# A change to a kernel

A Trainium2 kernel in raw Bass. Each change is traced through the code before it is run; then its result is given, and at the end why.

## The inputs

From the reference program:

~~~python
D_MODEL = 1024
BATCH = 1
SEQ = 256
DEPTH = 2
D_MIX = D_MODEL
CONV_W = D_MIX // 4
CONV_K = 31
POOL_W = D_MIX // 4
POOL_WINDOWS = (2, 4, 8, 16)
POOL_G = 4
POOL_GW = POOL_W // POOL_G
HEAD_DIM = 64
ATTN_W = D_MIX // 2
N_HEADS = ATTN_W // HEAD_DIM
IDX_HEADS = 4
IDX_DIM = 64
TOPK_MAX = 256
Q_BLOCK = 128
ROPE_THETA = 10000.0
PLE_DIM = 256
EPS = 1e-6
SPLITS = (CONV_W, CONV_W, CONV_W,
          POOL_W, POOL_W,
          ATTN_W, ATTN_W, ATTN_W, ATTN_W,
          IDX_HEADS * IDX_DIM, IDX_DIM, IDX_HEADS)
D_IN = 3 * CONV_W + 2 * POOL_W + 4 * ATTN_W + IDX_HEADS * IDX_DIM + IDX_DIM + IDX_HEADS
CTX_LEN = 256
GRID_W = 64
NEG_INF = -1e30
GLA_HEADS = 6
GLA_DK = 32
GLA_DV = 64
GLA_LOWRANK = 16
GLA_TAU = 16.0
GLA_CHUNK = 16
ROPE_BASE = 10000.0
SC_WIDTH = 256
SC_GROUPS = 4
NA_HEADS = 6
NA_DH = 64
NA_WIN_ROWS = 8
NA_WIN_COLS = 16
FFN_DIM = 2816
GLA_QK = GLA_HEADS * GLA_DK
GLA_V = GLA_HEADS * GLA_DV
NA_W = NA_HEADS * NA_DH
_drawn_inputs = setup_inputs
def setup_inputs(seed=0):
    out = dict(first_inputs(seed))
    for name, value in second_inputs(seed + 1).items():
        if name != "x":
            out[name + "_2"] = value
    return out
def setup_inputs(seed=0):
    import zlib
    import numpy as np
    out = dict(_drawn_inputs(seed))
    spreads = {}
    factors = {'conv_dw_b': 4.73,
     'conv_ln_b': 8.0,
     'conv_pw_b': 5.814,
     'pool_b': 6.271,
     'gla_wg2_fw_2': 2.916,
     'gla_bg_fw_2': 8.0,
     'gla_wg2_bw_2': 2.872,
     'gla_bg_bw_2': 8.0,
     'gla_norm_g_2': 6.386,
     'sc_conv_b_2': 8.0,
     'na_rpb_2': 64.0,
     'ffn_conv_b_2': 7.119,
     'norm_ffn_g_2': 2.962}
    for name, (base, spread) in spreads.items():
        noise = np.random.default_rng([zlib.crc32(name.encode()), seed]).standard_normal(out[name].shape)
        drawn = base * np.exp(spread * noise) if base else spread * noise
        out[name] = __import__('jax').numpy.asarray(drawn.astype(out[name].dtype))
    for name, factor in factors.items():
        out[name] = (out[name] * factor).astype(out[name].dtype)
    return out
~~~

## The kernel

This version passes the check below. Parts that the changes do not touch are left out, as marked.

~~~python
from contextlib import ExitStack
import numpy as np
import concourse.bass as bass
from concourse import mybir
F32 = mybir.dt.float32
F32R = mybir.dt.float32r
ALU = mybir.AluOpType
ACT = mybir.ActivationFunctionType
AX_X = mybir.AxisListType.X
P = 128
T = 256
TC = 512
TT = T // P
NTOK = TC // P
D = 1024
KS = D // P
DEPTH = 2
UNIT = 1024
EPS = 1e-6
# ... lines 20 to 46 left out
GH, GDK, GDV = 6, 32, 64
NAH = 6
FFN = 2816
FT = FFN // P
CH = 32
# ... lines 52 to 60 left out
def param_columns():
    cols, at = {}, 0
# ... lines 63 to 80 left out
ROW_TILES = 12
# ... lines 82 to 88 left out
RAW, SPL, AHEAD = 4, 3, 2
# ... lines 90 to 93 left out
    def add(ws, unsplit=False):
# ... lines 95 to 135 left out
def layout(names):
    out, at = {}, 0
# ... lines 138 to 145 left out
def build(nc, ws, prm, crep, cc, c1, c2, xt, ptin, mat1, wgp, nab, out):
    with ExitStack() as ctx:
        sems = {}
        def S(name):
            if name not in sems:
                sems[name] = ctx.enter_context(nc.semaphore(name))
            return sems[name]
        def sb(stack, name, shape, dt=F32):
            return stack.enter_context(nc.sbuf_tensor(name, shape, dt))
        X = sb(ctx, "X", [P, KS, TC])
        NHI = sb(ctx, "NHI", [P, KS, TC], F32R)
        NLO = sb(ctx, "NLO", [P, KS, TC], F32R)
        RAWB = sb(ctx, "RAWB", [P, RAW, UNIT])
        WHI = sb(ctx, "WHI", [P, SPL, UNIT], F32R)
        WLO = sb(ctx, "WLO", [P, SPL, UNIT], F32R)
        CST = sb(ctx, "CST", [P, NCC])
        PRM = sb(ctx, "PRM", [P, NPC])
        MOD = sb(ctx, "MOD", [P, DEPTH, 48, 2])
        GM = sb(ctx, "GM", [P, KS, 2])
        CV2 = sb(ctx, "CV2", [P, KS, 40])
# ... lines 166 to 171 stand in the diff
        def prm_col(name, i=0, n=1):
            a = PC[name] + i
            return PRM[:, a:a + n]
# ... lines 175 to 245 left out
        TB2 = sb(st, "TB2", [P, KS, TC])
# ... lines 247 to 255 left out
        bank = [ctx.enter_context(nc.psum_tensor(f"bank{i}", [P, 512], F32)) for i in range(8)]
# ... lines 257 to 281 left out
        def keys(j, c, nt):
            if j == 0:
                at, w = CH * (c * (c + 1) // 2), CH * (c + 1)
            elif j == 1:
                at, w = 320 + (0, 128, 256, 320)[c], (128, 128, 64, 32)[c]
            else:
                at, w = 672 + c * P, P
# ... lines 289 to 300 left out
        def state(kind, j, h):
            if j == 2:
                at = 1536 + P * kind + GDV * (h - 4)
            else:
                at = (512 * j if kind < 2 else 1024 + T * j) + T * (kind % 2) + GDV * h
# ... lines 306 to 310 left out
            def nth(self, name, k=1):
                self.seen[name] = self.seen.get(name, 0) + k
                return self.seen[name]
# ... lines 314 to 321 left out
        def ends_pair(it, uc=False):
# ... lines 323 to 416 left out
        def _(pe):
            me = Side(pe, "pe")
            held, made = {}, {}
# ... lines 420 to 527 left out
            def first_values():
# ... lines 529 to 547 left out
                units = {}
# ... lines 549 to 564 left out
            def half_sums(c, sq):
                b, last = 4 + c, sq.shape[1] - 1
# ... lines 567 to 571 left out
                pe.wait_ge(S("sq_ready"), me.nth("sq_ready"))
# ... lines 573 to 577 left out
                ins.then_inc(S("ms_ready"), 1)
                read_by(b, "ms_eps")
            def half_spread(c):
                b = 4 + c
                pe.wait_ge(S("r_tok"), me.nth("r_tok"))
# ... lines 583 to 586 left out
                ins.then_inc(S("r_spread"), 1)
                if c == 1:
                    held[4] = held[5] = (S("t_ready"), me.nth("t_ready", 2 * KS))
            def last_tile_by_halves(slabs, rhs, sq, spread_at):
                units, b0 = [], me.next_tile()
                for c in range(2):
# ... lines 593 to 596 left out
                    for s in range(slabs):
# ... lines 598 to 608 left out
                        if c == 1 and s % 8 == 7 and s != slabs - 1:
                            ins.then_inc(S("unit_done"), 1)
                    ins.then_inc(S("lat_made" if c == 0 else "unit_done"), 1)
# ... lines 612 to 614 left out
            def pair_by_halves():
# ... lines 616 to 621 left out
                for i, (s, c) in enumerate(HALF_ORDER):
# ... lines 623 to 626 left out
                    given = ("l_split", "x_split")[c]
                    pe.wait_ge(S(given), me.nth(given))
                    w, at = slice(s * P, (s + 1) * P), slice(c * T, (c + 1) * T)
                    for b, (hi, lo) in tiles:
# ... lines 631 to 634 left out
                        if (s, c) == HALF_ORDER[-1]:
                            ins.then_inc(S("unit_done"), 1)
                for b, _ in tiles:
                    read_by(b, "up_freed")
            def values_by_halves():
                def part(u, c, done, between=None):
                    hi, lo = units[u]
                    given = ("l_split", "x_split")[c]
                    for i in range(4):
# ... lines 644 to 647 left out
                        if i in (0, 2) and u < 3 or i < 2 and u == 3:
                            pe.wait_ge(S(given), me.nth(given))
# ... lines 650 to 658 left out
                    if done:
                        ins.then_inc(S("unit_done"), 1)
                units = {}
# ... lines 662 to 681 left out
            def stats_behind(m, n, sq):
# ... lines 683 to 686 left out
                nt, last = n // P, sq.shape[1] - 1
                for k in (0, last):
                    if k == 0:
# ... lines 690 to 697 stand in the diff
                read_by(4, "ms_eps")
            def attention(items, score, p, pt_bank, out, uc=False, between=None):
                n = len(items)
# ... lines 701 to 722 left out
                                ins = nc.tensor.transpose(bank[b][:, c0 + k * P:c0 + (k + 1) * P], p[:, j % 3, e, k * P:(k + 1) * P], cst("ident"))
# ... lines 724 to 739 left out
            def gathered_sums(sq, done, freed):
                if 4 in held:
                    pe.wait_ge(*held[4])
                for k in range(2):
                    for t in range(TT):
                        ins = nc.tensor.matmul(bank[4][:, 0:TT], sq[:, k, t * P:(t + 1) * P], PICK[:, NTOK - 1 - t:NTOK - 1 - t + TT],
                                               start=(k == 0 and t == 0), stop=(k == 1 and t == TT - 1))
                ins.then_inc(S(done), 1)
                read_by(4, freed)
            def weighted_sums(s):
# ... lines 750 to 752 left out
                pe.wait_ge(S("sq_ready"), me.nth("sq_ready"))
                for k in (s, s + 1):
                    for t in range(TT):
                        ins = nc.tensor.matmul(bank[4][:, 0:2 * TT], Y1[:, k, t * P:(t + 1) * P],
                                               PICK2[:, k, 2 * (TT - 1 - t):2 * (2 * TT - 1 - t)],
                                               start=(k == 0 and t == 0), stop=(k == KS - 1 and t == TT - 1))
# ... lines 759 to 769 stand in the diff
                def beside_values1(u):
                    if u == 1 - l:
                        pe.wait_ge(S("sq_sum"), me.nth("sq_sum", KS // 2 - 1))
                        me.nth("sq_ready", KS // 2)
                        pe.wait_ge(S("ones_set"), 1)
                        gathered_sums(Y1, "ms_ready", "ms_eps")
                    if u == 2 - l:
                        pe.wait_ge(S("ld_cst"), 16)
                        spread_scales("r_tok", "r_spread")
# ... lines 779 to 878 left out
                def channel_mean(b, src, given, freed):
                    pe.wait_ge(S(given), me.nth(given))
# ... lines 881 to 896 left out
                def ple():
                    hi, lo = unit()
                    for j in range(4):
# ... lines 900 to 907 left out
                        ins.then_inc(S("unit_done" if j == 3 else "ple_ready"), 1)
# ... lines 909 to 965 left out
            for l in range(DEPTH):
                uc = l < DEPTH - 1
                n, rhs = (TC, x_all) if uc else (T, x_lat)
                seqs = 2 if uc else 1
# ... lines 970 to 1031 left out
                            ins = nc.tensor.transpose(bank[b][:, k * P:(k + 1) * P], KX[:, j, k * P:(k + 1) * P], cst("ident"))
# ... lines 1033 to 1204 left out
                attention(items2(uc), score2, L2, lambda e: (4 + e, 0), pv2, uc, end_of_gated)
# ... lines 1206 to 1208 left out
                ins.then_inc(S("unit_done"), 1)
                read_by(3, "wo_freed")
                for m in range(KS):
# ... lines 1212 to 1218 stand in the diff
                    fm(KS, n, rhs, "up_freed")
                for m in range(KS - 1 if uc else KS):
                    fm(FT, n, lambda s: (HHI[:, s, 0:n], HLO[:, s, 0:n]), "wo_freed", "hid_split" if m == 0 else None)
                if uc:
# ... lines 1223 to 1225 left out
            spread_scales("r_tok", "r_spread")
        @block.scalar
        def _(act):
            me = Side(act, "act")
            split = 0
            def A(out, in_, func=ACT.Copy, **kw):
                return nc.scalar.activation(out, in_, func, **kw)
            def split_to(n):
                nonlocal split
                while split < min(n, NW):
                    u, k, w = W_AT[split], SPLIT_NO[split], WIDTHS[split]
                    split += 1
                    if NATIVE[split - 1]:
                        continue
                    act.wait_ge(S(f"raw{u % RAW}"), 16 * (u // RAW + 1))
                    if k >= SPL:
                        act.wait_ge(S("unit_done"), SPLIT_W[k - SPL] + 1)
                    A(WHI[:, k % SPL, 0:w], RAWB[:, u % RAW, 0:w]).then_inc(S("hi_ready"), 1)
            def rest(n=1):
                for _ in range(n):
                    me.u += 1
                    split_to(me.u + AHEAD)
            def unit(n=1):
                rest(n)
                act.wait_ge(S("unit_done"), me.u)
            def made_values(j, n):
                if j < n - 1:
                    act.wait_ge(S("v_made"), me.nth("v_made"))
                else:
                    act.wait_ge(S("unit_done"), me.u)
            def shift_hi(l, n, shift, rests=()):
                for s in range(KS):
                    if s in rests:
                        rest()
                    for c in range(n // T):
                        w = slice(c * T, (c + 1) * T)
                        act.wait_ge(S("t_ready"), me.nth("t_ready"))
                        A(NHI[:, s, w], TB2[:, s, w], ACT.Identity, bias=MOD[:, l, shift + s, c:c + 1]).then_inc(S("xh_ready"), 1)
# ... lines 1264 to 1269 left out
                A(ROWS[:], bank[b][:]).then_inc(S("rows_copied"), 1)
            made_rows = [0]
# ... lines 1272 to 1282 stand in the diff
                    if i == sq_at:
                        act.wait_ge(S("wo_freed"), me.nth("wo_freed"))
                        A(sq[:, sq.shape[1] - 1, T:TC], X[:, KS - 1, T:TC], ACT.Square).then_inc(S("sq_ready"), 1)
                    if i in rests:
                        rest()
# ... lines 1288 to 1306 stand in the diff
                            act.wait_ge(S("sq_used"), 2 * summed[0] + (m - 5) // 2)
                        squares(n, sq, m - 3, min(m - 3, ring - 2))
                    if m >= KS:
                        act.wait_ge(S("wo_freed"), me.nth("wo_freed"))
                        if m == KS and m - 2 >= ring:
# ... lines 1312 to 1317 stand in the diff
                A(NHI[:, s, 0:T], X[:, s, 0:T], ACT.Identity, scale=prm_col(f"norm{l}", s)).then_inc(S("xh_ready"), 1)
            def split_hi(n, src, o, given, slabs=range(KS), first=0):
                for s in slabs:
                    act.wait_ge(S(given), me.nth(given))
                    A(NHI[:, first + s, o:o + n], src[:, s, 0:n]).then_inc(S("xh_ready"), 1)
            def softmax(items, lbuf, ptbuf, stb, scale, done, together, between=None):
                n = len(items)
                for i in range(n + 2):
                    if i < n:
                        k, nk = i % 3, items[i][2]
                        act.wait_ge(S("l_ready"), me.nth("l_ready"))
                        for e in range(2):
                            A(lbuf[:, k, e, 0:nk], lbuf[:, k, e, 0:nk], ACT.Exp, bias=stb[:, k, 1, e:e + 1], scale=scale,
# ... lines 1331 to 1333 left out
                    if i >= 2:
                        j = i - 2
                        nk = items[j][2]
                        if j >= 2:
                            act.wait_ge(S("pv_done"), me.nth("pv_done"))
                            done(items[j - 2])
# ... lines 1340 to 1345 left out
                                A(ptbuf[:, j % 2, e, 0:nk], bank[4 + e][:, 0:nk]).then_inc(S("pt_freed"), 1)
                for j in (n - 2, n - 1):
# ... lines 1348 to 1353 stand in the diff
                    for k in range(KS // 2):
                        act.wait_ge(S(f"ld_x{k}"), 16)
                        for s in (2 * k, 2 * k + 1):
                            unscaled_hi(l, s)
# ... lines 1358 to 1364 stand in the diff
                for s in range(KS):
                    if s in (2, 5, 7):
                        rest()
# ... lines 1368 to 1371 left out
                    if s == 0:
                        act.wait_ge(S("r_spread"), l + 1)
# ... lines 1374 to 1376 left out
                act.wait_ge(S("r_tok"), me.nth("r_tok"))
                for t in range(TT):
                    made_values(t, TT)
                    A(V1[:, t, :], bank[6 + t][:], ACT.Identity, scale=GR[:, 3, t:t + 1]).then_inc(S("v_freed"), 1)
# ... lines 1381 to 1399 left out
                def beside(t):
# ... lines 1401 to 1406 left out
                    if l > 0 and 1 <= t <= 4:
                        A(PL[:, 2 * t - 2:2 * t, :], X[:, 2 * t - 2:2 * t, T:TC], ACT.Square).then_inc(S("csq_ready"), 1)
# ... lines 1409 to 1418 left out
                for t in range(UNDIVIDED):
# ... lines 1420 to 1422 left out
                    A(Z[:, t, :], Z[:, t, :], ACT.Identity, bias=prm_col(f"bin{l}", t)).then_inc(S("z_freed"), 1)
                    beside(t)
                for t in range(UNDIVIDED, NZ1):
                    if t == NZ1 - 1:
                        act.wait_ge(S("xc_ready"), me.nth("xc_ready"))
                        A(CT[:], CV[:], ACT.Square).then_inc(S("conv_sq"), 1)
                        split_to(me.u + 2 + AHEAD)
                    unit()
                    A(Z[:, t, :], bank[t % 4 if t < ATTEND_FROM - 1 else t % 2][:, 0:T], ACT.Identity,
                      bias=prm_col(f"bin{l}", t)).then_inc(S("z_freed"), 1)
# ... lines 1433 to 1484 left out
                def ple(u, tiles):
                    for j in tiles:
                        if j < 3:
                            act.wait_ge(S("ple_ready"), me.nth("ple_ready"))
                        else:
                            act.wait_ge(S("unit_done"), me.u)
# ... lines 1491 to 1504 left out
                for m in range(2):
                    act.wait_ge(S("pw_ready"), me.nth("pw_ready"))
                    A(CT[:, m, :], bank[6 + m][:, 0:T], ACT.Identity, bias=prm_col(f"pwb{l}", m)).then_inc(S("pw_freed"), 1)
                split_hi(T, CT, 0, "y_ready", range(2))
                for m in range(KS):
                    rest()
                    if m >= 1:
                        act.wait_ge(S("wo_freed"), me.nth("wo_freed"))
                        A(ZH[:, m - 1, :], X[:, m - 1, 0:T]).then_inc(S("xh_ready"), 1)
                act.wait_ge(S("wo_freed"), me.nth("wo_freed"))
                A(ZH[:, KS - 1, :], X[:, KS - 1, 0:T]).then_inc(S("xh_ready"), 1)
                me.tile += KS
                for m in range(KS + 2):
# ... lines 1518 to 1526 left out
                        unscaled_hi(1, m - 2)
                    if l > 0 and m < KS:
# ... lines 1529 to 1534 stand in the diff
            act.wait_ge(S("pw_freed"), 2 * DEPTH)
            me.seen["z_freed"] = NZ1 * DEPTH
            for l in range(DEPTH):
                uc = l < DEPTH - 1
                n = TC if uc else T
                seqs = 2 if uc else 1
# ... lines 1541 to 1574 left out
                def cross_exponentials():
                    act.wait_ge(S("ref_ready"), me.nth("ref_ready"))
                    act.wait_ge(S("pads_set"), l + 1)
                    for j, d, r in SETS:
                        for q in range(seqs):
                            near, far = q * T + P * (1 - d), q * T + P * d
                            at = 512 + q * T + P * (1 - d) if j == 2 else j * T + q * P
# ... lines 1582 to 1591 left out
                def key_exponentials(j):
                    act.wait_ge(S("ek_centred"), me.nth("ek_centred"))
                    a, b = ((0, 320), (320, 672), (672, 1184))[j]
                    A(EK[:, a * 2 * seqs:b * 2 * seqs], EK[:, a * 2 * seqs:b * 2 * seqs], ACT.Exp).then_inc(S("ex_ready"), 1)
# ... lines 1596 to 1598 left out
                if l == 0:
                    for s in range(KS):
# ... lines 1601 to 1603 left out
                        A(NHI[:, s, 0:T], TB2[:, s, 0:T], ACT.Identity, bias=MOD[:, l, SH1 + s, 0:1]).then_inc(S("xh_ready"), 1)
# ... lines 1605 to 1626 left out
                for i in range(NFIRST, NZ2):
                    tile(i)
                    if i == NFIRST:
                        split_to(me.u + 1 + AHEAD)
                        act.wait_ge(S("act_chain"), me.nth("act_chain"))
                        A(GTA, GTA, ACT.Ln, bias=1.0).then_inc(S("gln_ready"), 1)
# ... lines 1633 to 1638 left out
                    if i == 8:
                        split_to(me.u + 1 + AHEAD)
                        cross_exponentials()
# ... lines 1642 to 1647 stand in the diff
                        key_exponentials(2)
                    if i == 13:
                        act.wait_ge(S("z_freed"), me.nth("z_freed", 13))
                        A(ZB[:, Z2["r"]:Z2["r"] + 3, 0:n], ZB[:, Z2["r"]:Z2["r"] + 3, 0:n], ACT.Silu).then_inc(S("rsilu_ready"), 1)
                    if i == 14:
                        for j in range(3):
                            act.wait_ge(S("kt_ready"), me.nth("kt_ready"))
                            for a, b in ((0, TC),) if uc else ((0, P), (T, TC)):
# ... lines 1656 to 1658 left out
                for k in range(3):
                    act.wait_ge(S("gpv_done"), me.nth("gpv_done"))
                    A(OM[:, k, 0:n], bank[O_BANK[k]][:, 0:n], ACT.Square).then_inc(S("osq_ready"), 1)
# ... lines 1662 to 1671 left out
                def done2(it):
                    if ends_pair(it, uc):
# ... lines 1674 to 1677 left out
                if l == 0:
                    act.wait_ge(S("o_freed"), me.nth("o_freed", 2 * DEPTH))
                softmax(items2(uc), L2, PT2, ST2, 1.0, done2, False, end_of_gated)
# ... lines 1681 to 1687 stand in the diff
                    if p < FT:
                        for w in range(2):
                            unit()
# ... lines 1691 to 1693 left out
                            A(CF[:, w, p % 3, 0:n], bank[me.next_tile()][:, 0:n], ACT.Identity,
                              bias=prm_col(f"fb{l}", j), scale=prm_col(f"fw{l}", 2 * FT + j)).then_inc(S("centre_ready"), 1)
# ... lines 1696 to 1700 left out
                        A(CREP2[:], CREP2[:], ACT.Silu).then_inc(S("crep_ready"), 1)
                    if p >= 2:
                        act.wait_ge(S("hid_ready"), me.nth("hid_ready"))
# ... lines 1704 to 1710 stand in the diff
            V = nc.vector
            split = 0
            def split_to(n):
                nonlocal split
                while split < min(n, NW):
                    u, k, w = W_AT[split], SPLIT_NO[split], WIDTHS[split]
                    split += 1
                    if NATIVE[split - 1]:
                        continue
                    dve.wait_ge(S("hi_ready"), k + 1)
                    V.tensor_tensor(WLO[:, k % SPL, 0:w], RAWB[:, u % RAW, 0:w], WHI[:, k % SPL, 0:w].bitcast(F32),
                                    ALU.subtract).then_inc(S("lo_ready"), 1)
            def rest(n=1):
                for _ in range(n):
                    me.u += 1
                    split_to(me.u + AHEAD)
            def unit(n=1):
                rest(n)
                dve.wait_ge(S("unit_done"), me.u)
            def rsqrt(m, g, t, out, done="dve_chain", beside=None):
                dve.wait_ge(S("rs_guess"), me.nth("rs_guess"))
                for o, last in ((g, "dve_chain"), (out, done)):
# ... lines 1733 to 1738 left out
                    V.scalar_tensor_tensor(o, t, 1.5, g, ALU.add, ALU.mult).then_inc(S(last), 1)
                    dve.wait_ge(S(last), me.nth(last))
            def add_squares(m, n, sq):
                if m < KS - 2:
                    return
                at = min(2 * (m - 5), sq.shape[1] - 2)
                dve.wait_ge(S("sq_ready"), me.nth("sq_ready", 2 if m == KS - 2 else 1))
                if m == KS - 1:
                    dve.wait_ge(S("sq_used"), me.nth("sq_used"))
                V.tensor_tensor(sq[:, 0:2, 0:n], sq[:, 0:2, 0:n], sq[:, at:at + 2, 0:n], ALU.add).then_inc(S("sq_used"), 1)
                if m == KS - 1:
                    dve.wait_ge(S("sq_used"), me.nth("sq_used"))
                    V.tensor_tensor(sq[:, 0, 0:n], sq[:, 0, 0:n], sq[:, 1, 0:n], ALU.add).then_inc(S("dve_chain"), 1)
                    dve.wait_ge(S("dve_chain"), me.nth("dve_chain"))
                    dve.wait_ge(S("sq_ready"), me.nth("sq_ready"))
                    V.tensor_tensor(sq[:, 0, 0:n], sq[:, 0, 0:n], sq[:, sq.shape[1] - 2, 0:n], ALU.add).then_inc(S("sq_gathered"), 1)
                    me.nth("sq_ready")
            def stats(n):
                nt = n // P
                dve.wait_ge(S("ms_ready"), me.nth("ms_ready"))
                V.tensor_scalar(GR[:, 0, 0:nt], bank[4][:, 0:nt], EPS, None, ALU.add).then_inc(S("ms_eps"), 1)
                rsqrt(*(GR[:, i, 0:nt] for i in (0, 2, 1, 3)), "r_tok")
                dve.wait_ge(S("r_spread"), me.nth("r_spread"))
            def gather_squares(k):
                dve.wait_ge(S("sq_ready"), me.nth("sq_ready", 2 if k == 1 else 1))
                V.tensor_tensor(Y1[:, 0:2, :], Y1[:, 0:2, :], Y1[:, 2 * k:2 * k + 2, :], ALU.add).then_inc(S("sq_sum"), 1)
                dve.wait_ge(S("sq_sum"), me.nth("sq_sum"))
            def divide(l, t):
                dve.wait_ge(S("unit_done"), (4 + NZ1 + 2 + 2 * KS) * l + 4 + t + 1)
# ... lines 1768 to 1772 left out
            def split_lo(n, src, o, done, slabs=range(KS)):
                for s in slabs:
                    dve.wait_ge(S("xh_ready"), me.nth("xh_ready"))
                    V.tensor_tensor(NLO[:, s, o:o + n], src[:, s, 0:n], NHI[:, s, o:o + n].bitcast(F32), ALU.subtract).then_inc(S(done), 1)
            def modulation(b, tiles=1):
                l, first = taken[0] // ROW_TILES, 4 * (taken[0] % ROW_TILES)
                taken[0] += tiles
                dve.wait_ge(S("cols_ready"), me.nth("cols_ready"))
                for i in range(tiles):
                    at = slice(first + 4 * i, first + 4 * i + 4)
                    made = bank[b][:, 0:8 * tiles].rearrange("p (j r c) -> p j r c", j=4, c=2)[:, :, i, :]
# ... lines 1784 to 1786 left out
            def dot():
                k = me.nth("dot") - 1
                u, tile = D_AT[k], DOT_TILES[k // 4]
                l, at = tile // ROW_TILES, 4 * (tile % ROW_TILES) + k % 4
# ... lines 1791 to 1794 left out
                for c in range(DOT_N[k]):
                    if k > 0 or c > 0:
                        dve.wait_ge(S("dot_summed"), me.nth("dot_summed"))
                    V.tensor_tensor_reduce(out=prod[:], in0=RAWB[:, u % RAW, :], in1=rep[:, c, :], scale=1.0,
                                                 scalar=prm_col(f"bada{l}", at), op0=ALU.mult, op1=ALU.add,
                                                 accum_out=MOD[:, l, at, c:c + 1]).then_inc(S("dot_summed"), 1)
            def softmax(items, bias, lbuf, stb, scale, together, between=None):
                n = len(items)
                for i in range(n + 1):
                    if i < n:
# ... lines 1805 to 1808 left out
                        for e in range(2):
                            V.tensor_tensor_reduce(out=lbuf[:, k, e, 0:nk], in0=bank[(2 * i + e) % 3][:, 0:nk], in1=bias(items[i], e),
# ... lines 1811 to 1816 left out
                    if i >= 1:
# ... lines 1818 to 1820 left out
                        dve.wait_ge(S("dve_chain"), me.nth("dve_chain"))
                        for e in range(2):
# ... lines 1823 to 1828 stand in the diff
            V.memset(PICK2[:], 0.0).then_inc(S("dve_chain"), 1)
            dve.wait_ge(S("dve_chain"), me.nth("dve_chain"))
# ... lines 1831 to 1833 left out
            for l in range(DEPTH):
                if l == 0:
                    dve.wait_ge(S("ld_gain"), 16)
                    for k in range(KS // 2):
                        for s in (2 * k, 2 * k + 1):
                            unscaled_lo(l, s)
                        split_to((1, 1, 2, 2)[k])
# ... lines 1841 to 1843 left out
                dve.wait_ge(S("ms_ready"), me.nth("ms_ready"))
                V.tensor_scalar(GR[:, 0, 0:TT], bank[4][:, 0:TT], EPS, None, ALU.add).then_inc(S("ms_eps"), 1)
# ... lines 1846 to 1869 left out
                def rope(g, done):
# ... lines 1871 to 1880 left out
                    V.tensor_tensor(z, z, rt, ALU.add).then_inc(S(done), 1)
                    dve.wait_ge(S(done), me.nth(done))
# ... lines 1883 to 1951 left out
                for t in range(NZ1):
# ... lines 1953 to 1971 left out
                    if l > 0 and t == CTX_SUMS_AT + 1:
                        dve.wait_ge(S("csum_ready"), 1)
                        V.tensor_scalar(GR[:, 0, 0:TT], bank[4][:, 0:TT], EPS, None, ALU.add).then_inc(S("csum_eps"), 1)
# ... lines 1975 to 2018 left out
                V.tensor_scalar(MS1[:, 0, :], bank[5][:, 0:T], EPS, None, ALU.add).then_inc(S("cvar_eps"), 1)
# ... lines 2020 to 2031 left out
                if l > 0:
# ... lines 2033 to 2035 left out
                    V.tensor_tensor(GF[:], GM[:, :, 0], prm_col("fin1", 0, KS), ALU.mult).then_inc(S("gf_made"), 1)
                    dve.wait_ge(S("rc_copied"), 1)
                me.tile += KS
                for m in range(KS):
# ... lines 2040 to 2043 left out
                    V.tensor_tensor(X[:, m, 0:T], X[:, m, 0:T], bank[me.next_tile()][:, 0:T], ALU.add).then_inc(S("wo_freed"), 1)
# ... lines 2045 to 2053 left out
                for m in range(KS):
# ... lines 2055 to 2058 left out
                    V.tensor_tensor(X[:, m, 0:T], X[:, m, 0:T], PL[:, m, :], ALU.add).then_inc(S("x_new"), 1)
# ... lines 2060 to 2074 left out
            dve.wait_ge(S("ms_ready"), me.nth("ms_ready"))
            sums = bank[4][:, 0:2 * TT].rearrange("p (t k) -> p t k", k=2)
            V.tensor_scalar(GR[:, 0, TT:], sums[:, :, 0], EPS, None, ALU.add).then_inc(S("dve_chain"), 1)
            dve.wait_ge(S("dve_chain"), me.nth("dve_chain"))
            V.scalar_tensor_tensor(GR[:, 0, 0:TT], GR[:, 0, TT:], EPS, sums[:, :, 1], ALU.mult, ALU.add).then_inc(S("ms_eps"), 1)
            rsqrt(*(GR[:, i, :] for i in (0, 2, 1, 3)), "r_tok")
            me.seen["r_spread"] = DEPTH + 1
            dve.wait_ge(S("r_spread"), DEPTH + 1)
            me.seen["t_ready"] = KS * DEPTH
            for s in range(KS + 1):
# ... lines 2085 to 2089 left out
                if s >= 1:
                    dve.wait_ge(S("xh_ready"), me.nth("xh_ready"))
                    dve.wait_ge(S("t_ready"), me.nth("t_ready"))
                    V.scalar_tensor_tensor(NLO[:, s - 1, 0:T], TB2[:, s - 1, 0:T], MOD[:, 0, SH1 + s - 1, 0:1],
                                           NHI[:, s - 1, 0:T].bitcast(F32), ALU.add, ALU.subtract).then_inc(S("x_split"), 1)
            for s in range(KS):
                V.scalar_tensor_tensor(X[:, s, 0:T], X[:, s, 0:T], prm_col("fin1", s), bank[4][:, T:TC],
                                       ALU.mult, ALU.mult).then_inc(S("x_new"), 1)
            def modulate(l, n, gain, shift, scale, rests=()):
                seqs = n // T
                V.scalar_tensor_tensor(GM[:, :, 0:seqs], MOD[:, l, scale:scale + KS, 0:seqs], 1.0, bl(prm_col(gain, 0, KS), seqs),
                                       ALU.add, ALU.mult).then_inc(S("dve_chain"), 1)
                dve.wait_ge(S("dve_chain"), me.nth("dve_chain"))
                stats(n)
                def scaled(s, c):
                    w = slice(c * T, (c + 1) * T)
                    V.scalar_tensor_tensor(TB2[:, s, w], X[:, s, w], GM[:, s, c:c + 1], bank[4][:, w],
                                           ALU.mult, ALU.mult).then_inc(S("t_ready"), 1)
                def low(s, c):
                    w = slice(c * T, (c + 1) * T)
                    dve.wait_ge(S("xh_ready"), me.nth("xh_ready"))
                    dve.wait_ge(S("t_ready"), me.nth("t_ready"))
                    return V.scalar_tensor_tensor(NLO[:, s, w], TB2[:, s, w], MOD[:, l, shift + s, c:c + 1],
                                                  NHI[:, s, w].bitcast(F32), ALU.add, ALU.subtract)
                for s in range(KS + 1):
                    if s in rests:
# ... lines 2116 to 2121 stand in the diff
                        ins.then_inc(S("x_split"), 1)
                    if s < KS and seqs == 2:
                        scaled(s, 1)
            def last_residual(l, gate):
                dve.wait_ge(S("unit_done"), tile_end[0])
                V.scalar_tensor_tensor(X[:, KS - 1, T:TC], bank[6][:, 0:T], MOD[:, l, gate + KS - 1, 1:2], X[:, KS - 1, T:TC],
                                       ALU.mult, ALU.add).then_inc(S("wo_freed"), 1)
            tile_end = [0]
            def modulate_by_halves(l, gain, shift, scale, before, beside_hidden, residual_at, root_at, rests, split_at=None):
                V.scalar_tensor_tensor(GM[:], MOD[:, l, scale:scale + KS, :], 1.0, bl(prm_col(gain, 0, KS), 2),
                                       ALU.add, ALU.mult).then_inc(S("dve_chain"), 1)
                dve.wait_ge(S("dve_chain"), me.nth("dve_chain"))
                me.nth("sq_ready")
                def root(c, beside=None):
                    g = slice(TT * c, TT * (c + 1))
                    dve.wait_ge(S("ms_ready"), me.nth("ms_ready"))
                    V.tensor_scalar(GR[:, 0, g], bank[4 + c][:, 0:TT], EPS, None, ALU.add).then_inc(S("ms_eps"), 1)
# ... lines 2139 to 2156 left out
                dve.wait_ge(S("wo_freed"), me.nth("wo_freed", KS - 1))
                dve.wait_ge(S("wo_lat"), me.nth("wo_lat"))
                if residual_at == 0:
                    last_residual(*before)
                dve.wait_ge(S("r_spread"), me.nth("r_spread"))
                for i in range(2 * KS + 1):
# ... lines 2163 to 2172 left out
                    if i == KS - 2:
                        low(i - 1)
                        dve.wait_ge(S("r_spread"), me.nth("r_spread"))
                        dve.wait_ge(S("wo_freed"), me.nth("wo_freed"))
# ... lines 2177 to 2182 left out
            def residual(l, n, gate, units, sq, dots=(), halves=False):
                for m in range(KS):
                    if halves and m == KS - 1:
                        rest()
                        add_squares(m, n, sq)
                        tile_end[0] = me.u + units - 1
                        dve.wait_ge(S("lat_made"), me.nth("lat_made"))
# ... lines 2190 to 2206 stand in the diff
            for l in range(DEPTH):
                uc = l < DEPTH - 1
                n = TC if uc else T
                seqs = 2 if uc else 1
                nt = 2 * seqs
                if uc:
                    rest(2)
                else:
                    modulate_by_halves(l, f"nmix{l}", SH1, SC1, (l - 1, G2), True, 3, 4, (-1, 2, 4, 13))
                    rest(2)
# ... lines 2217 to 2298 left out
                def keep_own_heads():
# ... lines 2300 to 2310 left out
                    V.tensor_tensor(SZ[:, 1536:1920].rearrange("p (q v) -> p q v", v=P)[:, kinds, :],
                                    bank[6][:, 0:384].rearrange("p (q v) -> p q v", v=P)[:, kinds, :],
                                    bc(c2v("bd2"), 1 + seqs), ALU.mult).then_inc(S("sz_ready"), 1)
                def masks(i):
# ... lines 2315 to 2325 left out
                    last = across(bank[4][:], 4)
                    V.tensor_tensor(across(two, 2), last[:, :, 0:2, :], mask("maskf", 2), ALU.mult)
                    V.tensor_tensor(across(OM[:, 2, 0:T], 2), last[:, :, 2:4, :], mask("maskb", 2), ALU.mult).then_inc(S("am_read"), 1)
# ... lines 2329 to 2337 left out
                def output_eps():
                    dve.wait_ge(S("oms_ready"), me.nth("oms_ready"))
                    V.tensor_scalar(GS[:, 0, 0:6 * nt], bank[4][:, 0:6 * nt], EPS, None, ALU.add).then_inc(S("oms_eps"), 1)
# ... lines 2341 to 2572 left out
def kernel(**inp):
# ... lines 2574 to 2578 left out
    at = 0
# ... lines 2580 to 2668 left out
~~~

## The check

Each version is built for the chip and then run in the instruction-level simulator with its race detector on. The run must end, and the outputs must be finite and agree with the reference within bounds. A version can fail by a data race, a semaphore race, a deadlock, NaN or inf, wrong values, a read of memory that it has not written, or a refusal by the build. The simulator fills memory that was never written with NaN and refuses most reads of bytes that still belong to an earlier tile. The race detector takes semaphore waits and drains, with what follows from them, as order. Queue order serves between TensorE's matmuls and transposes, except in the row-tile case below; on another engine it does not order a compute instruction's write after an earlier compute instruction's read, whatever the distance. It also counts as data races, when nothing orders them, two engines on one PSUM bank and 32-partition quadrant, reads included; two matmuls from different row tiles of one tiling mode into one bank and quadrant; and two Pool instructions in which different Q7 cores both read or both write the same 16 partitions, the cores being counted from each operand's start partition. A wait on an engine's compute instruction covers its earlier compute instructions. Most reads of SBUF or PSUM bytes last written under another tensor's name are refused, padding included.

## Change 1, to the kernel above

~~~diff
--- before.py
+++ after.py
@@ -166,6 +166,8 @@
         ROWS = sb(ctx, "ROWS", [P, 512])
         GR = sb(ctx, "GR", [P, 4, 2 * TT])
         PICK = sb(ctx, "PICK", [P, 2 * NTOK - 1])
+        EPSC = sb(ctx, "EPSC", [P, 1])
+        WARM = sb(ctx, "WARM", [P, 1])
         def cst(name):
             a, n = CC[name]
             return CST[:, a:a + n]
@@ -690,8 +692,9 @@
                         pe.wait_ge(S("sq_gathered"), me.nth("sq_gathered"))
                     else:
                         me.nth("sq_ready", KS // 2)
-                        pe.wait_ge(S("sq_ready"), me.nth("sq_ready"))
                     for t in range(nt):
+                        if k > 0 and t % TT == 0:
+                            pe.wait_ge(S("sq_ready"), me.nth("sq_ready"))
                         ins = nc.tensor.matmul(bank[4][:, 0:nt], sq[:, k, t * P:(t + 1) * P], PICK[:, NTOK - 1 - t:NTOK - 1 - t + nt],
                                                start=(k == 0 and t == 0), stop=(k == last and t == nt - 1))
                 ins.then_inc(S("ms_ready"), 1)
@@ -759,11 +762,13 @@
                 if s == KS - 2:
                     ins.then_inc(S("ms_ready"), 1)
                     read_by(4, "ms_eps")
-            def spread_scales(given, done, n=TT):
+            def spread_scales(given, done, n=TT, by_halves=False):
                 pe.wait_ge(S(given), me.nth(given))
                 pe.wait_ge(*held[4])
                 for t in range(n):
                     ins = nc.tensor.transpose(bank[4][:, t * P:(t + 1) * P], GR[:, 3, t:t + 1].broadcast_to([P, P]), cst("ident"))
+                    if by_halves and t == TT - 1:
+                        ins.then_inc(S(done), 1)
                 ins.then_inc(S(done), 1)
             for l in range(DEPTH):
                 zb = NZ1 * l
@@ -1212,7 +1217,9 @@
                     if m > 0:
                         fm(KS, n, rhs, "wo_freed")
                     stats_behind(m, n, SQ2)
-                spread_scales("r_tok", "r_spread", n // P)
+                spread_scales("r_tok", "r_spread", n // P, uc)
+                if uc:
+                    made["wo_lat"] = made.get("wo_lat", 0) + 1
                 held[4] = (S("t_ready"), me.nth("t_ready", KS * seqs))
                 fm_side_by_side(AHEAD, n, rhs, "up_freed", "x_split")
                 for m in range(AHEAD, 2 * FT):
@@ -1272,11 +1279,16 @@
             def guess(m, g, given):
                 act.wait_ge(S(given), me.nth(given))
                 A(g, m, ACT.Abs_reciprocal_sqrt).then_inc(S("rs_guess"), 1)
+            def guess_of_sums(b, first, n):
+                act.wait_ge(S("ms_ready"), me.nth("ms_ready"))
+                A(GR[:, 2, first:first + n], bank[b][:, 0:n], ACT.Abs_reciprocal_sqrt, bias=EPSC[:]).then_inc(S("rs_guess"), 1)
+            def load_root_table():
+                A(WARM[:], EPSC[:], ACT.Abs_reciprocal_sqrt)
             def squares(n, sq, s, k):
                 A(sq[:, k:k + 2, 0:n], X[:, s:s + 2, 0:n], ACT.Square).then_inc(S("sq_ready"), 1)
             summed = [0]
             def shift_by_halves(l, shift, beside_hidden, sq, sq_at, root_at, rests, split_at=None):
-                guess(GR[:, 0, 0:TT], GR[:, 2, 0:TT], "ms_eps")
+                guess_of_sums(4, 0, TT)
                 if -1 in rests:
                     rest()
                 for i, (s, c) in enumerate(HALF_ORDER):
@@ -1288,19 +1300,25 @@
                     if i == split_at:
                         split_to(me.u + 1 + AHEAD)
                     if i == root_at:
-                        guess(GR[:, 0, TT:], GR[:, 2, TT:], "ms_eps")
+                        guess_of_sums(5, TT, TT)
                     act.wait_ge(S("t_ready"), me.nth("t_ready"))
                     A(NHI[:, s, c * T:(c + 1) * T], scaled_half(s, c, beside_hidden), ACT.Identity,
                       bias=MOD[:, l, shift + s, c:c + 1]).then_inc(S("xh_ready"), 1)
             def residual(n, units, sq, halves=False):
                 ring = sq.shape[1]
                 for m in range(KS + 2):
-                    if halves and m == KS + 1:
+                    if n == TC and m == KS + 1:
                         act.wait_ge(S("wo_lat"), me.nth("wo_lat"))
                         A(sq[:, ring - 1, 0:T], X[:, KS - 1, 0:T], ACT.Square).then_inc(S("sq_ready"), 1)
+                        if not halves:
+                            act.wait_ge(S("wo_freed"), me.nth("wo_freed"))
+                            A(sq[:, ring - 1, T:TC], X[:, KS - 1, T:TC], ACT.Square).then_inc(S("sq_ready"), 1)
                         continue
-                    if m < KS:
-                        rest(1 if halves and m == KS - 1 else units)
+                    last = m == KS - 1
+                    if m < KS and not (last and units == 1):
+                        rest(1 if halves and last else units)
+                    if last:
+                        load_root_table()
                     if m >= 3 and m % 2 == 1 and m < KS:
                         act.wait_ge(S("wo_freed"), me.nth("wo_freed", 2))
                         if m - 3 >= ring:
@@ -1312,6 +1330,8 @@
                             act.wait_ge(S("sq_used"), 2 * summed[0] + (m - 4) // 2)
                         k = min(KS, ring) - 2 + m - KS
                         A(sq[:, k, 0:n], X[:, m - 2, 0:n], ACT.Square).then_inc(S("sq_ready"), 1)
+                    if m == KS and units == 1:
+                        rest()
                 summed[0] += 1
                 me.tile += KS
             def unscaled_hi(l, s):
@@ -1348,6 +1368,7 @@
                     act.wait_ge(S("pv_done"), me.nth("pv_done"))
                     done(items[j])
             act.dma_start(PRM[:, 0:KS], prm[:, 0:KS]).then_inc(S("ld_gain"), 16)
+            act.wait_ge(S("eps_set"), 1)
             act.wait_ge(S("ld_gain"), 16)
             for l in range(DEPTH):
                 if l == 0:
@@ -1358,7 +1379,7 @@
                         squares(T, Y1, 2 * k, 2 * k)
                         split_to((1, 1, 2, 2)[k])
                 rest(2 if l == 0 else 1)
-                guess(GR[:, 0, 0:TT], GR[:, 2, 0:TT], "ms_eps")
+                guess_of_sums(4, 0, TT)
                 if l > 0:
                     rest()
                 zb = NZ1 * l
@@ -1529,6 +1550,8 @@
                         act.wait_ge(S("tc_ready"), m + 1)
                         A(NHI[:, m, T:TC], TBC[:, m, :], ACT.Identity, bias=MOD[:, 0, SH1 + m, 1:2]).then_inc(S("xh_ready"), 1)
             rest()
+            me.nth("ms_ready")
+            me.nth("ms_eps", DEPTH)
             guess(GR[:, 0, :], GR[:, 2, :], "ms_eps")
             act.wait_ge(S("x_split"), me.nth("x_split", KS * DEPTH))
             act.wait_ge(S("y_split"), me.nth("y_split", KS * DEPTH))
@@ -1642,6 +1665,8 @@
                     if i == 9:
                         query_exponentials()
                     if i == 10:
+                        if not uc:
+                            split_to(me.u + 1 + AHEAD)
                         key_exponentials(0)
                         key_exponentials(1)
                     if i == 11:
@@ -1681,7 +1706,7 @@
                 act.wait_ge(S("y_split"), me.nth("y_split", KS))
                 me.from_bank_3()
                 residual(n, 1, SQ2)
-                guess(GR[:, 0, 0:n // P], GR[:, 2, 0:n // P], "ms_eps")
+                guess_of_sums(4, 0, n // P)
                 shift_hi(l, n, SH2)
                 act.wait_ge(S("x_split"), me.nth("x_split", KS))
                 for p in range(FT + 2):
@@ -1704,7 +1729,7 @@
                         A(HHI[:, p - 2, 0:n], CF[:, 1, (p - 2) % 3, 0:n]).then_inc(S("hh_ready"), 1)
                 act.wait_ge(S("hid_split"), me.nth("hid_split", 3))
                 residual(n, 3, SQF, uc)
-            guess(GR[:, 0, 0:TT], GR[:, 2, 0:TT], "ms_eps")
+            guess_of_sums(4, 0, TT)
         @block.vector
         def _(dve):
             me = Side(dve, "dve")
@@ -1823,6 +1848,7 @@
                             V.tensor_scalar(lbuf[:, k, e, 0:nk], lbuf[:, k, e, 0:nk], stb[:, k, 3, e:e + 1], None,
                                             ALU.mult).then_inc(S("p_ready"), 1)
                 me.nth("pt_ready", min(3, n) * (1 if together else 2))
+            V.memset(EPSC[:], EPS).then_inc(S("eps_set"), 1)
             V.memset(PICK[:], 0.0).then_inc(S("dve_chain"), 1)
             dve.wait_ge(S("dve_chain"), me.nth("dve_chain"))
             V.memset(PICK[:, NTOK - 1:NTOK], 1.0 / D).then_inc(S("ones_set"), 1)
@@ -2116,6 +2142,8 @@
                         rest()
                     if s < KS:
                         scaled(s, 0)
+                    if s == 0 and seqs == 2:
+                        dve.wait_ge(S("r_spread"), me.nth("r_spread"))
                     if s >= 1:
                         for c in range(seqs):
                             ins = low(s - 1, c)
@@ -2190,17 +2218,25 @@
                         V.scalar_tensor_tensor(X[:, m, 0:T], bank[me.next_tile()][:, 0:T], MOD[:, l, gate + m, 0:1], X[:, m, 0:T],
                                                ALU.mult, ALU.add).then_inc(S("wo_lat"), 1)
                         continue
-                    rest(units)
+                    late = m == KS - 1 and units == 1
+                    if not late:
+                        rest(units)
                     for _ in range(dots[m] if dots else 0):
                         dot()
                     add_squares(m, n, sq)
-                    dve.wait_ge(S("unit_done"), me.u)
+                    dve.wait_ge(S("unit_done"), me.u + late)
                     b = bank[me.next_tile()]
                     for c in range(n // T):
                         w = slice(c * T, (c + 1) * T)
                         ins = V.scalar_tensor_tensor(X[:, m, w], b[:, w], MOD[:, l, gate + m, c:c + 1], X[:, m, w],
                                                      ALU.mult, ALU.add)
+                        if n == TC and m == KS - 1 and c == 0:
+                            ins.then_inc(S("wo_lat"), 1)
+                            me.nth("wo_lat")
+                            me.nth("sq_ready")
                     ins.then_inc(S("wo_freed"), 1)
+                    if late:
+                        rest()
             def seq(ap, n):
                 return ap.rearrange("p (s t) -> p s t", t=T)
             dve.wait_ge(S("x_new"), me.nth("x_new", KS * (DEPTH + 1)))
~~~

### Trace

1. Hunks in diff order.
 - New SBUF tensors EPSC and WARM, each [P, 1] fp32.
 - PE `stats_behind`: for k = last, the `sq_ready` wait moves inside the t loop, one wait at every t with t % TT == 0.
 - PE `spread_scales`: new `by_halves`, an extra `r_spread` increment at t = TT-1.
 - PE per-layer call: passes `uc`, and advances `made["wo_lat"]` when uc.
 - ACT: new `guess_of_sums` (reads a PSUM bank after `ms_ready`, bias EPSC, writes GR[:, 2], raises `rs_guess`) and `load_root_table` (writes WARM).
 - ACT `shift_by_halves`: both guesses now read banks 4 and 5.
 - ACT `residual`: last square split in halves on `wo_lat` and `wo_freed`, a table load at m = KS-1, and `rest` deferred when units == 1.
 - ACT: `eps_set` wait; stage-one guess from bank 4; count adjustments `ms_ready` +1 and `ms_eps` +DEPTH; an added `split_to` at i == 10; two more guesses from bank 4.
 - DVE: memset of EPSC with `eps_set`; an extra `r_spread` wait in `modulate`; `residual` raises `wo_lat` on the c = 0 write and defers `rest`.

2. EPSC and WARM. EPSC is written by `V.memset(EPSC[:], EPS).then_inc(S("eps_set"), 1)`, and ACT runs `act.wait_ge(S("eps_set"), 1)` before its loop over l. No printed `guess_of_sums` or `load_root_table` call comes before that wait, so no unwritten byte is read. The bias is a [128, 1] SBUF operand, which ACTIVATE accepts. WARM is written only by ACT and read by no printed line. Growth is 8 bytes a partition before padding.

3. `stats_behind`. With n = TC, nt = 4 and TT = 2, k = last waits at t = 0 and t = 2, so two `sq_ready` counts are used. ACT `residual` with n == TC and `halves` False now makes two increments for slab KS-1, lat half after `wo_lat` and context half after `wo_freed`. With n = T, nt = 2 and there is one wait; ACT's `m >= KS` branch gives one square. DVE adds `me.nth("sq_ready")` once at m = KS-1 when n == TC and `halves` is False, beside the one inside `add_squares`, so its count also goes up by two. The counts agree.

4. `r_spread`. With uc, nt = 4: increments at t = 1 and t = 3. DVE `stats` waits the first, then `scaled(0, 0)` reads bank[4][:, 0:T]; the added wait at s == 0 precedes `scaled(s, 1)`. Does `scaled(0, 0)` read bank 4 while PE still transposes into columns 256 to 511 of it? PE raises `r_spread` on the transpose of t = 1 and goes on to t = 2 and t = 3 with no wait for DVE. `scaled(0, 0)` needs only the first of the two increments. So a PE write and a DVE read of bank 4, over all quadrants, have nothing between them. The Trainium skill's PSUM page says a different address in the same bank and quadrant still collides. This one stays open as a fault on its own.

5. The changed roots come earlier in the run. `guess_of_sums` reads:
 `act.wait_ge(S("ms_ready"), me.nth("ms_ready"))`
 `A(GR[:, 2, first:first + n], bank[b][:, 0:n], ACT.Abs_reciprocal_sqrt, bias=EPSC[:])`.
 The old guess waited on `ms_eps` and read GR[:, 0] in SBUF. The removed wait ordered ACT behind DVE's `V.tensor_scalar(GR[:, 0, 0:TT], bank[4][:, 0:TT], EPS, None, ALU.add).then_inc(S("ms_eps"), 1)`.
 That DVE line is unchanged, and it too starts right after `dve.wait_ge(S("ms_ready"), me.nth("ms_ready"))`.

6. First trip, l = 0 of stage one. PE `gathered_sums(Y1, "ms_ready", "ms_eps")` raises `ms_ready` to 1. DVE passes its wait at 1 and reads bank[4][:, 0:2] on 128 partitions. ACT passes its wait at 1 and reads the same columns and partitions. Is there an order through another path?
 - DVE before ACT: it would need ACT to wait on `ms_eps` or something after it. ACT's preceding `rest(2)` can wait only on `raw` and `unit_done`. PE's next use of bank 4 is the spread, which waits `r_tok`; that comes from DVE's `rsqrt`, which itself waits `rs_guess` from this ACT read. So nothing on PE before the guess can carry the order through the spread, and no printed PE line before it waits on `ms_eps`.
 - ACT before DVE: DVE's `rs_guess` wait is in `rsqrt`, after the `tensor_scalar`. The `ms_ready` wait stands directly before the read, and no ACT signal raised after the guess precedes it.
 Both reads are therefore unordered on one bank and all four quadrants. The PSUM page counts ScalarE read against VectorE read on one bank and quadrant as a collision, and the check counts reads too.

7. The same pair recurs. In `stats`, nt = 4 or 2 columns of bank 4 are read by DVE after `ms_ready`, and ACT's `guess_of_sums(4, 0, n // P)` after the same count. In `modulate_by_halves`, `root(c)` reads bank[4 + c] after `ms_ready`, and ACT reads bank 4 and bank 5 in `shift_by_halves`. The final guess before the vector block repeats it as well.

8. `ms_ready` bookkeeping on ACT. Stage one uses counts 1 and 2. The weighted sums at the stage boundary raise it to 3, which `me.nth("ms_ready")` skips, since that root keeps `guess(GR[:, 0, :], ..., "ms_eps")`. For that guess `me.nth("ms_eps", DEPTH)` sets 2, and the wait is at 3. The counts hold and no deadlock follows here.

9. `residual` deferral. On DVE with units == 1, `late` makes the wait `me.u + 1`, then `rest()` brings `me.u` to the same value afterwards. ACT defers its `rest` to m == KS, or, for n == TC, also m == KS, before the `continue` at KS+1. Each engine still rests KS times. Whether the delayed splits feed a unit that PE needs before the last tile rests on AHEAD = 2; the tile's own unit was split two units earlier, so nothing stalls by these lines.

10. Ranking. Step 6 is met first, at layer 0's first root, and on every schedule, because a missing order does not depend on timing. Step 4 is a second fault of the same kind, later. No build refusal or earlier hang appears in the printed lines. The forecast is that the race detector reports ACT and DVE both on PSUM bank 4.

Verdict before the run: it fails with a data race (chance of passing: 4 in 100).

### Result

The version failed with a data race.

~~~text
PsumBankConflict: PSUM bank conflict (core 0): Activation READ(bank4) and the earlier DVE READ(bank4) both use PSUM bank 4, partitions 0-31, and nothing orders them: the earlier instruction is DVE instruction #22 and engine Activation is only synchronized with DVE instructions through #19.
Prior Instruction I-12304 : DVE TensorScalarPtr wait:S[ms_ready]>=1 out=[dt.float32@GR_set:[[16, 128], [1, 2]]] in=[dt.float32@bank4_set:[[512, 128], [1, 2]], 0.000001] op0=AluOpType.add reverse0=False op1=AluOpType.bypass reverse1=False apply_transpose=False is_tensor_scalar_addr=False is_scalar_tensor_tensor=False is_tensor_tensor_scan=False negate_second_output=False  update:S[ms_eps]++1
Current Instruction I-9816 : ACT Activation wait:S[ms_ready]>=1 out=[dt.float32@GR_set+8:[[16, 128], [1, 2]]] in=[dt.float32@bank4_set:[[512, 128], [1, 2]], dt.float32@EPSC_set:[[1, 128], [1, 1]], 1, 0] func=ActivationFunctionType.Abs_reciprocal_sqrt  update:S[rs_guess]++1
~~~

## Trying a fix

Step 6: I-12304 (DVE #22) and I-9816 (ACT) both read bank4 on `ms_ready` 1; ACT is synchronized only through #19. DVE's three printed reads must wait for `rs_guess`, keeping ACT's guess early. Step 4's fault needs the second `r_spread` wait before `scaled(0, 0)`.

~~~diff
--- before.py
+++ after.py
@@ -1782,4 +1782,5 @@
                 nt = n // P
                 dve.wait_ge(S("ms_ready"), me.nth("ms_ready"))
+                dve.wait_ge(S("rs_guess"), me.nth("rs_guess", 0) + 1)
                 V.tensor_scalar(GR[:, 0, 0:nt], bank[4][:, 0:nt], EPS, None, ALU.add).then_inc(S("ms_eps"), 1)
                 rsqrt(*(GR[:, i, 0:nt] for i in (0, 2, 1, 3)), "r_tok")
@@ -1869,4 +1870,5 @@
                 rest(2 if l == 0 else 1)
                 dve.wait_ge(S("ms_ready"), me.nth("ms_ready"))
+                dve.wait_ge(S("rs_guess"), me.nth("rs_guess", 0) + 1)
                 V.tensor_scalar(GR[:, 0, 0:TT], bank[4][:, 0:TT], EPS, None, ALU.add).then_inc(S("ms_eps"), 1)
                 rsqrt(*(GR[:, i, 0:TT] for i in (0, 2, 1, 3)), "r_tok")
@@ -2141,8 +2143,8 @@
                     if s in rests:
                         rest()
+                    if s == 0 and seqs == 2:
+                        dve.wait_ge(S("r_spread"), me.nth("r_spread"))
                     if s < KS:
                         scaled(s, 0)
-                    if s == 0 and seqs == 2:
-                        dve.wait_ge(S("r_spread"), me.nth("r_spread"))
                     if s >= 1:
                         for c in range(seqs):
@@ -2164,4 +2166,5 @@
                     g = slice(TT * c, TT * (c + 1))
                     dve.wait_ge(S("ms_ready"), me.nth("ms_ready"))
+                    dve.wait_ge(S("rs_guess"), me.nth("rs_guess", 0) + 1)
                     V.tensor_scalar(GR[:, 0, g], bank[4 + c][:, 0:TT], EPS, None, ALU.add).then_inc(S("ms_eps"), 1)
                     rsqrt(*(GR[:, i, g] for i in (0, 2, 1, 3)), "r_tok", beside)
~~~

Each DVE read of the sums now follows ACT's read, and `ms_eps` then covers both reads for PE. `me.nth("rs_guess", 0) + 1` names the count that `rsqrt` takes next without consuming it. Bank 4 is read only after its last transpose. The risks are a deadlock if ACT's rests before a guess need DVE work that left-out lines place after the sums' read, and a final root outside `stats`. A pass is likelier than not. Chance of passing: 74 in 100.

The patched version failed with a data race.

~~~text
RaceCondition: Single-core race (core 0)
READ(GR) without proper synchronization with prior op WRITE(GR) which is DVE instruction #22, but this READ is only synchronized with DVE instructions through #19.
Prior Instruction I-12305 : DVE TensorScalarPtr wait:S[rs_guess]>=1 out=[dt.float32@GR_set:[[16, 128], [1, 2]]] in=[dt.float32@bank4_set:[[512, 128], [1, 2]], 0.000001] op0=AluOpType.add reverse0=False op1=AluOpType.bypass reverse1=False apply_transpose=False is_tensor_scalar_addr=False is_scalar_tensor_tensor=False is_tensor_tensor_scan=False negate_second_output=False  update:S[ms_eps]++1
[cut]
~~~

### A second try, on top of the first

The bank conflict is gone, and the first patch fell short. I-12305, DVE #22, writes GR[:, 0, 0:2] from bank4, and a later READ(GR) covers DVE only through #19. The message is cut before the reader; it is likely `rsqrt`, on DVE. In the old order ACT's guess waited for `ms_eps`, so DVE's `rs_guess` wait also covered that write. The change took `ms_eps` out of that chain, and now `rs_guess` even precedes the write. DVE must wait for its own `ms_eps` after each of the three reads of sums, since deep pipelines give no order here. Its count must also step over the increment at the stage boundary, where `guess` still waits for `ms_eps` and carries the order.

~~~diff
--- before.py
+++ after.py
@@ -1784,4 +1784,5 @@
                 dve.wait_ge(S("rs_guess"), me.nth("rs_guess", 0) + 1)
                 V.tensor_scalar(GR[:, 0, 0:nt], bank[4][:, 0:nt], EPS, None, ALU.add).then_inc(S("ms_eps"), 1)
+                dve.wait_ge(S("ms_eps"), me.nth("ms_eps"))
                 rsqrt(*(GR[:, i, 0:nt] for i in (0, 2, 1, 3)), "r_tok")
                 dve.wait_ge(S("r_spread"), me.nth("r_spread"))
@@ -1872,4 +1873,5 @@
                 dve.wait_ge(S("rs_guess"), me.nth("rs_guess", 0) + 1)
                 V.tensor_scalar(GR[:, 0, 0:TT], bank[4][:, 0:TT], EPS, None, ALU.add).then_inc(S("ms_eps"), 1)
+                dve.wait_ge(S("ms_eps"), me.nth("ms_eps"))
                 rsqrt(*(GR[:, i, 0:TT] for i in (0, 2, 1, 3)), "r_tok")
                 if l > 0:
@@ -2106,4 +2108,5 @@
             dve.wait_ge(S("dve_chain"), me.nth("dve_chain"))
             V.scalar_tensor_tensor(GR[:, 0, 0:TT], GR[:, 0, TT:], EPS, sums[:, :, 1], ALU.mult, ALU.add).then_inc(S("ms_eps"), 1)
+            me.nth("ms_eps")
             rsqrt(*(GR[:, i, :] for i in (0, 2, 1, 3)), "r_tok")
             me.seen["r_spread"] = DEPTH + 1
@@ -2168,4 +2171,5 @@
                     dve.wait_ge(S("rs_guess"), me.nth("rs_guess", 0) + 1)
                     V.tensor_scalar(GR[:, 0, g], bank[4 + c][:, 0:TT], EPS, None, ALU.add).then_inc(S("ms_eps"), 1)
+                    dve.wait_ge(S("ms_eps"), me.nth("ms_eps"))
                     rsqrt(*(GR[:, i, g] for i in (0, 2, 1, 3)), "r_tok", beside)
                 def scaled(i):
~~~

The `ms_eps` wait stands directly behind DVE's write, so every later DVE read of GR[:, 0] follows it. It cannot deadlock, because the awaited instruction is already issued. The counts run 1 and 2 in stage one, 3 at the boundary and onward from 4 in stage two. The remaining risks are a left-out DVE line that already counts `ms_eps`, a final root outside `stats`, and another order that formerly came from ACT's `ms_eps` wait. Chance of passing: 77 in 100.

The patched version passed the check.

The pass bears out the order between the two bank reads and, together with the failed run before it, the need for a wait behind DVE's write; that `rsqrt` was the reader stays a guess, and the patched version was not run on a chip. It cures both. DVE's read of the sums now follows ACT's, and both `r_spread` waits precede `scaled(0, 0)`, so that overlap with the last transposes is given up. That move was not tested alone.

## Why change 1 failed

The deciding rule is the check's: two engines on one PSUM bank and quadrant conflict, reads included. The wait in `guess`, which took GR from SBUF, protected these lines before. The PSUM page of the Trainium skill gives ScalarE-read against VectorE-read as a collision whose readers mostly get wrong data, so the fault is real on a chip where the reads overlap. The second rule: program order on DVE does not order a read after its own write; a wait or a drain must.

The trace in hindsight. Step 6 decided the first fault. Its search for another path rests partly on left-out PE lines, and the message settled it. Step 7's last case still rests on a left-out DVE partner.

Step 5 saw the `ms_eps` wait go, but weighed only what it did between ACT and DVE. The same wait had also carried DVE's write of GR[:, 0] back to DVE's own later read. Step 10, which named only step 4's fault as a second one, missed this; the first try's run showed it.

Step 4's fault was never reported by a run: the first run ended at step 6's fault, which is met first, and the first patch already moved the wait. Step 9's finding of no stall agrees with the pass: the patched version keeps that deferral.

To carry over. When a change moves a ScalarE read from an SBUF copy to the PSUM bank behind it, check that some wait orders it against VectorE's own read of that bank and quadrant; sharing the producer's semaphore releases both readers and orders neither. Check also what else the dropped wait ordered, such as VectorE's later read of its own copy.
